# A change to a kernel

A Trainium2 kernel in Tile. Each change is traced through the code before it is run; then its result is given, and at the end why.

## The inputs

From the reference program:

~~~python
D_MODEL = 1024
BATCH = 1
SEQ = 256
DEPTH = 2
N_MIXERS = 2
A_CONFIGS = ((128, 1), (512, 4), (2048, 16))
A_GROUPS = len(A_CONFIGS)
A_HEADS = 16
A_HEAD_DIM = D_MODEL // A_HEADS
A_WIDTH = A_HEADS * A_HEAD_DIM
N_BUCKETS = 32
MAX_DISTANCE = 2048
B_HEADS = 4
B_DK = D_MODEL // 2 // B_HEADS
B_DV = D_MODEL // B_HEADS
B_QK = B_HEADS * B_DK
B_V = B_HEADS * B_DV
B_GATE_RANK = 16
B_TAU = 16.0
B_CHUNK = 64
B_IN = 2 * B_QK + B_V + B_GATE_RANK + B_V
D_FF = 2816
CONV_W = 3
EPS = 1e-6
NEG_INF = -1e30
N_A = (DEPTH + 1) // 2
N_B = DEPTH // 2
kernel_name = "hybrid_dilated_gla_convffn"
_drawn_inputs = setup_inputs
def setup_inputs(seed: int = 0) -> dict:
    key = jax.random.key(seed)
    ks = jax.random.split(key, 24)
    f32 = jnp.float32
    nrm = lambda k, shape, s: jax.random.normal(k, shape, f32) * s
    D = D_MODEL
    return {
        "x": nrm(ks[0], (BATCH, SEQ, D), 1.0),
        "c": nrm(ks[1], (BATCH, D), 1.0),
        "w_in_a": nrm(ks[2], (N_A, D, A_GROUPS * 3 * A_WIDTH), D ** -0.5),
        "w_out_a": nrm(ks[3], (N_A, A_WIDTH, D), A_WIDTH ** -0.5),
        "rel_bias": nrm(ks[4], (N_BUCKETS, A_GROUPS * A_HEADS), 0.5),
        "w_in_b": nrm(ks[5], (N_B, D, B_IN), D ** -0.5),
        "w_gate_b": nrm(ks[6], (N_B, B_GATE_RANK, B_QK), B_GATE_RANK ** -0.5),
        "b_gate_b": nrm(ks[7], (N_B, B_QK), 0.1),
        "gnorm_b": 1.0 + nrm(ks[8], (N_B, B_DV), 0.02),
        "w_out_b": nrm(ks[9], (N_B, B_V, D), B_V ** -0.5),
        "norm_mix": 1.0 + nrm(ks[10], (DEPTH, D), 0.02),
        "norm_ffn": 1.0 + nrm(ks[11], (DEPTH, D), 0.02),
        "w_ada": nrm(ks[12], (DEPTH, D, 6 * D), 0.5 * D ** -0.5),
        "b_ada": nrm(ks[13], (DEPTH, 6 * D), 0.02),
        "w_up": nrm(ks[14], (DEPTH, D, 2 * D_FF), D ** -0.5),
        "conv_w": nrm(ks[15], (DEPTH, CONV_W, 2 * D_FF), CONV_W ** -0.5),
        "conv_b": nrm(ks[16], (DEPTH, 2 * D_FF), 0.02),
        "w_down": nrm(ks[17], (DEPTH, D_FF, D), D_FF ** -0.5),
        "norm_final": 1.0 + nrm(ks[18], (D,), 0.02),
    }
def setup_inputs(seed=0):
    import zlib
    import numpy as np
    out = dict(_drawn_inputs(seed))
    spreads = {}
    factors = {'b_gate_b': 6.001,
     'gnorm_b': 8.0,
     'norm_mix': 6.756,
     'norm_ffn': 6.659,
     'conv_b': 6.834,
     'norm_final': 2.894}
    for name, (base, spread) in spreads.items():
        noise = np.random.default_rng([zlib.crc32(name.encode()), seed]).standard_normal(out[name].shape)
        drawn = base * np.exp(spread * noise) if base else spread * noise
        out[name] = __import__('jax').numpy.asarray(drawn.astype(out[name].dtype))
    for name, factor in factors.items():
        out[name] = (out[name] * factor).astype(out[name].dtype)
    return out
~~~

## The kernel

This version passes the check below. Parts that the changes do not touch are left out, as marked.

~~~python
import math
from contextlib import ExitStack, contextmanager
import numpy as np
import concourse.bass as bass
import concourse.tile as tile
from concourse import mybir
from concourse.masks import make_identity
from concourse._compat import with_exitstack
F32 = mybir.dt.float32
EXP_LN = "natural_log_exp_and_others"
F32R = mybir.dt.float32r
U32 = mybir.dt.uint32
AF = mybir.ActivationFunctionType
ALU = mybir.AluOpType
P = 128
D = 1024
T = 256
KT = D // P
E = 64
NPAIR = 8
NG = 3
FF = 2816
NFF = FF // P
NH_B = 4
CH = 64
EPS = 1e-6
NEG = -1e30
CONFIGS = ((128, 1), (512, 4), (2048, 16))
N_BUCKETS = 32
MAX_DISTANCE = 2048
ROWS = ((0, 512), (2, 128), (1, 128))
NROW = 768
KEYS = T + 2 * CH
C_BADA = 0
C_NMIX = C_BADA + 96
C_NFFN = C_NMIX + 16
C_NFIN = C_NFFN + 16
C_BG = C_NFIN + 8
C_GN = C_BG + 4
C_CW = C_GN + 2
C_CB = C_CW + 2 * 3 * 44
C_END = C_CB + 2 * 44
ADA_ORDER = [x for kt in range(KT) for x in ((0, kt), (1, kt))]
# ... lines 44 to 47 left out
def trunk(ctx: ExitStack, tc: tile.TileContext, I, out):
    nc = tc.nc
    PSUM = bass.MemoryType.PSUM
    const = ctx.enter_context(tc.tile_pool(name="const", bufs=1))
    state = ctx.enter_context(tc.tile_pool(name="state", bufs=1))
    wraw = ctx.enter_context(tc.tile_pool(name="wraw", bufs=4))
    wspl = ctx.enter_context(tc.tile_pool(name="wspl", bufs=3))
    tmp = ctx.enter_context(tc.tile_pool(name="tmp", bufs=3))
    psum = ctx.enter_context(tc.tile_pool(name="psum", bufs=2, space=PSUM))
    dram = ctx.enter_context(tc.tile_pool(name="dram", bufs=1, space=bass.MemoryType.DRAM))
    cycle = iter("pstspsts" * 1000)
    def bank(name="ps", tag=None):
        tag = tag or next(cycle)
        return psum.tile([P, 512], F32, tag=tag, name=name, bufs={"p": 2, "s": 4, "t": 2}[tag])
    mm = nc.tensor.matmul
    def exp_ln_after(last):
        with tc.issue_after(last.ins):
            nc.scalar.preload_act_table_set(EXP_LN)
    c_row = wspl.tile([P, 2048], F32, tag="whi", name="c_row")
    nc.scalar.dma_start(c_row[:1, :D], I["c"])
    x_all = state.tile([P, KT, T], F32, name="x_all")
# ... lines 69 to 71 left out
    small = const.tile([P, C_END], F32, name="small")
    nc.scalar.dma_start(small[:, :C_CW], I["small"][:, :C_CW])
    tab = const.tile([16, NG * N_BUCKETS], F32, name="tab")
    nc.scalar.dma_start(tab, I["rel_bias"])
    def col(at):
        return small[:, at : at + 1]
    ones_d = const.tile([P, P], F32, name="ones_d")
    nc.vector.memset(ones_d, 1.0 / D)
    ones_r = const.tile([P, P], F32R, name="ones_r")
    nc.vector.tensor_copy(ones_r, ones_d)
    eps = const.tile([P, 1], F32, name="eps")
    nc.vector.memset(eps, EPS)
    ident = const.tile([P, P], F32, name="ident")
    make_identity(nc, ident)
    one_b = const.tile([P, 32], F32, name="one_b")
    def scale_terms(sub):
        at = C_BADA + 24 * sub + 8
        b = small[:, at : at + 96].rearrange("p (l k) -> p l k", l=2)[:, :, 0:KT]
        g = small[:, (C_NMIX, C_NFFN)[sub] :][:, 0:16].rearrange("p (l k) -> p l k", l=2)
        return nc.vector.scalar_tensor_tensor(one_b[:, 16 * sub : 16 * sub + 16].rearrange("p (l k) -> p l k", l=2), b, 1.0, g,
                                              op0=ALU.add, op1=ALU.mult)
    @contextmanager
    def behind(*those):
        with ExitStack() as st:
            for i in those:
                st.enter_context(tc.issue_after(i.ins))
            yield
    def keep_warm(n, ps=None):
        ps = bank("warm", "p") if ps is None else ps
        for i in range(n):
            i = mm(ps[:, :P], ones_d, ones_d, start=True, stop=True)
        return i
    keep_warm(4)
    c_bc = const.tile([P, D], F32, name="c_bc")
    sq = wspl.tile([P, 2048], F32, tag="wlo", name="sq").rearrange("p (k t) -> p k t", k=KT)
# ... lines 107 to 116 left out
    def ada_chunk(l, n):
        raw = wraw.tile([P, 2048], F32, tag="raw", name="ada_raw")
        nc.sync.dma_start(raw, I["w_ada"][l, n])
        return modulation(raw, l, n)
    def modulation(raw, l, n, order=(0, 1), between=None):
        first = ()
        for s in order:
            piece, kt = ADA_ORDER[2 * n + s]
            dot = tmp.tile([P, 1], F32, tag="dot", name="dot", bufs=4)
# ... lines 126 to 129 left out
            m = state.tile([P, 1], F32, tag=f"mod{l}{piece}{kt}", name="mod")
# ... lines 131 to 143 left out
    def split(src, n, dmas=1, after=((), ()), late=(), low=()):
        raw = wraw.tile([P, 2048], F32, tag="raw", name="raw")
# ... lines 146 to 148 left out
        hi = wspl.tile([P, 2048], F32R, tag="whi", name="whi")
        lo = wspl.tile([P, 2048], F32R, tag="wlo", name="wlo")
# ... lines 151 to 159 left out
    def split_halves(src):
        raw = wraw.tile([P, 2048], F32, tag="raw", name="raw")
        nc.sync.dma_start(raw, src)
        hi = wspl.tile([P, 2048], F32R, tag="whi", name="whi")
        lo = wspl.tile([P, 2048], F32R, tag="wlo", name="wlo")
        own = [slice(D * i, D * i + D) for i in range(2)]
        def cast(i):
            return nc.scalar.copy(hi[:, own[i]], raw[:, own[i]])
        def low(i):
            return nc.vector.tensor_tensor(lo[:, own[i]], raw[:, own[i]], hi[:, own[i]].bitcast(F32), op=ALU.subtract)
        return (hi, lo), cast, low
    def mm3(ps, a, b, start, stop):
        mm(ps, a[0], b[0], start=start, stop=False)
        mm(ps, a[0], b[1], start=False, stop=False)
        return mm(ps, a[1], b[0], start=False, stop=stop)
    def hpart(name, dt, n=KT):
        return [state.tile([P, T], dt, tag=f"{name}{k}", name=name) for k in range(n)]
    norm_ops = []
    def rstd_of(squares, n=D, tag=None, between=None):
# ... lines 179 to 186 left out
        ln = tmp.tile([P, T], F32, tag="ln", name="ln", bufs=2)
        nc.scalar.activation(ln, ps[:, :T], AF.Ln, bias=eps[:, 0:1], scale=D / n)
        r = tmp.tile([P, T], F32, tag="rstd", name="rstd", bufs=2)
        norm_ops[:] = a, nc.scalar.activation(r, ln, AF.Exp, scale=-0.5)
        return r
    sums = {}
    def add_square(kt):
        sq = tmp.tile([P, T], F32, tag="sq", name="sq")
        i = nc.scalar.activation(sq, x[kt], AF.Square)
        def add(part, other):
            acc = tmp.tile([P, T], F32, tag="sqacc", name="sqacc")
            last_sum[:] = [(nc.gpsimd if kt < 3 else nc.vector).tensor_tensor(acc, sums[part], other, op=ALU.add)]
            sums[part] = acc
# ... lines 200 to 209 left out
    def shift(pool, columns):
        pad = pool.tile([P, columns], F32, tag=f"pad{len(pads)}", name="pad")
        pads.append(pad)
# ... lines 213 to 216 left out
    def by_residue(ap):
        return ap.rearrange("p (i r) -> p r i", r=4)
    def in_order(ap):
        return ap.rearrange("p (r i) -> p i r", r=4)
    def grouped(ap):
        return ap.rearrange("p (r i) -> p r i", r=4)
    def as_tokens(ap):
        return ap.rearrange("p (i r) -> p i r", r=4)
    chain = {}
    squared = [None, None]
    def normed(l, sub, r, kt):
        xr = tmp.tile([P, T], F32, tag="xr", name="xr")
        a, sh = mod[l, 3 * sub + 1, kt], mod[l, 3 * sub, kt]
        nc.vector.scalar_tensor_tensor(xr, x[kt], a[:, 0:1], r, op0=ALU.mult, op1=ALU.mult)
        hi, lo = h_hi[kt][:, :], h_lo[kt][:, :]
        i = nc.scalar.activation(hi, xr, AF.Identity, bias=sh[:, 0:1])
        j = nc.vector.scalar_tensor_tensor(
            lo, xr, sh[:, 0:1], hi.bitcast(F32), op0=ALU.add, op1=ALU.subtract
        )
        chain[kt] = chain[7] = i, j
        return h_hi[kt], h_lo[kt]
    early_all = state.tile([P, KT, T + 16], F32, name="early_x")
    early_x = [early_all[:, kt, :] for kt in range(KT)]
    last_x, last_sum = [None, None], []
    def shift_columns(l, sub):
        with behind(*chain[7]):
            for kt in range(KT):
                nc.scalar.copy(early_x[kt][:, T : T + 1], mod[l, 3 * sub, kt])
    sixth = [None]
    def scale(l, sub, kt):
        i = nc.scalar.mul(early_x[kt][:, 0:T], x[kt], mod[l, 3 * sub + 1, kt][:, 0:1])
        if kt == 5:
            sixth[:1] = [i]
    def load_early(src):
        early = wraw.tile([P, 2048], F32, tag="raw", name="raw")
        nc.sync.dma_start(early[:, 0 : KT * P], src[:, 0 : KT * P])
        return early
    def all_normed(l, sub, tag, early):
        ps = bank("early", tag)
        def products(tiles):
            for kt in tiles:
                mm(ps[:, 0 : T + 1], early[:, P * kt : P * kt + P], early_x[kt][:, 0 : T + 1],
                   start=(kt == 0), stop=(kt == KT - 1))
# ... lines 260 to 263 left out
        def whole(out):
            dot = tmp.tile([P, 1], F32, tag="dot", name="dot", bufs=4)
            nc.scalar.copy(dot, ps[:, T : T + 1])
            nc.vector.tensor_tensor(out, ps[:, 0:T], r, op=ALU.mult)
            nc.scalar.activation(out, out, AF.Identity, bias=dot[:, 0:1])
            return out
        return [normed(l, sub, r, kt) for kt in range(KT)], whole
    def residual(l, sub, kt, ps):
        g = mod[l, 3 * sub + 2, kt]
        with behind(*(last_sum if kt == 7 else ())):
            i = last_x[kt // 7] = nc.vector.scalar_tensor_tensor(x[kt], ps, g[:, 0:1], x[kt], op0=ALU.mult, op1=ALU.add)
        if kt < 6:
            squared[1] = i
    def parts(w, at, n=P):
        return w[0][:, at : at + n], w[1][:, at : at + n]
    rows_d = dram.tile([16, NROW], F32, name="rows_d")
    at_pool = tc.tile_pool(name="att", bufs=2)
    att = at_pool.__enter__()
    shift(att, 24)
    rows = att.tile([16, NROW], F32, tag="pt", name="rows")
    nc.gpsimd.memset(rows, NEG)
    for at, step, n, entry, entry_step in _bias_runs():
# ... lines 286 to 289 left out
    def load_bias(u):
        r, both = rows_d[:, :], []
        for hh in range(2):
            b = att.tile([P, KEYS + 2], F32, tag=f"bias{hh}", name="bias")
            at = r.offset + (2 * u + hh) * NROW
            for odd in range(2):
                own = slice(CH * odd, CH * odd + CH)
                nc.gpsimd.dma_start(b[own, 2 * CH :], bass.AP(r.tensor, at + odd, [[4, CH], [1, T + 2]]))
                last_bias[0] = nc.gpsimd.dma_start(b[own, 0 : 2 * CH].rearrange("p (g x) -> p g x", g=2),
                                  bass.AP(r.tensor, at + 512, [[1, CH], [P, 2], [1, CH]]))
            both.append(b[:, :])
        return both
# ... lines 302 to 318 left out
    def load(kt):
        chunk = rooms[0] if kt % 2 else wraw.tile([P, 2048], F32, tag="raw", name="ada_raw")
        for c in (slice(D, 2 * D), slice(0, D)) if kt < 4 else (slice(0, 2 * D),):
            nc.sync.dma_start(chunk[:, c], I["w_ada"][0, kt][:, c])
        raw = wraw.tile([P, 2048], F32, tag="raw", name="raw")
        for c in pieces if kt < 4 else (slice(0, 15 * P),):
            last_load[0] = nc.sync.dma_start(raw[:, c], I["w0"][kt][:, c])
        raw0.append(raw)
        w0.append([wspl.tile([P, 2048], F32R, tag=f"w{part}", name=f"w{part}") for part in ("hi", "lo")])
        return chunk
    def dots(kt, between=None):
        chunk = load(kt)
        with behind(on_dve[0], on_act[0]):
            on_act[0] = modulation(chunk, 0, kt, (1, 0), between)
        on_dve[0] = last_dot[0]
    def scaled(kt):
        xr[kt] = tmp.tile([P, T], F32, tag="xr", name="xr")
        with behind(on_dve[0]):
            on_dve[0] = nc.vector.scalar_tensor_tensor(xr[kt], x[kt], mod[0, 1, kt][:, 0:1], r, op0=ALU.mult, op1=ALU.mult)
    def shifted(kt):
        with behind(on_act[0]):
            on_act[0] = nc.scalar.activation(h_hi[kt][:, :], xr[kt], AF.Identity, bias=mod[0, 0, kt][:, 0:1])
    def rest_of(kt):
        with behind(on_dve[0]):
            on_dve[0] = nc.vector.scalar_tensor_tensor(h_lo[kt][:, :], xr[kt], mod[0, 0, kt][:, 0:1], h_hi[kt][:, :].bitcast(F32),
                                                       op0=ALU.add, op1=ALU.subtract)
        chain[kt] = chain[7] = on_act[0], on_dve[0]
        h.append((h_hi[kt], h_lo[kt]))
    def cast(kt, half):
        c = pieces[half]
        with behind(on_act[0]):
            on_act[0] = nc.scalar.copy(w0[kt][0][:, c], raw0[kt][:, c])
    def low(kt, half):
        c = pieces[half]
        with behind(on_dve[0]):
            on_dve[0] = nc.vector.tensor_tensor(w0[kt][1][:, c], raw0[kt][:, c], w0[kt][0][:, c].bitcast(F32), op=ALU.subtract)
    def tile_of(kt):
        def first_cast(last):
            on_act[0] = last
            cast(kt, 0)
            return on_act[:1]
        dots(kt, first_cast)
        scaled(kt)
        shifted(kt)
        cast(kt, 1)
# ... lines 364 to 380 left out
    def next_ada():
        if rest:
            ada_chunk(*rest.pop(0))
    here = rest[:18]
    del rest[:18]
    def room_load(i):
        l, n = here[i]
        nc.gpsimd.dma_start(rooms[i % 2], I["w_ada"][l, n])
    called = iter(range(len(here)))
    def room_ada():
        i = next(called)
        modulation(rooms[i % 2], *here[i])
        if i + 2 < len(here):
            room_load(i + 2)
        elif i % 2:
            nc.gpsimd.dma_start(x_all, I["xT"])
# ... lines 397 to 413 left out
    def maxima(s, bias):
        m = tmp.tile([P, 16], F32, tag="m", name="m")
        prob = [att.tile([P, KEYS + 2], F32, tag="prob", name="prob", bufs=6) for _ in range(4)]
        for i in range(4):
            h, b = i // 2, bias[i % 2]
            n = KEYS + 2 * h
            back = bass.AP(b.tensor, b.offset + n - 1, [b.ap[0], [-1, n]])
            last_max[0] = nc.vector.tensor_tensor_reduce(
                prob[i][:, 0:n], s[i][:, 0:n], back,
                op0=ALU.add, op1=ALU.max, scale=1.0, scalar=-3e38, accum_out=m[:, i : i + 1],
            )
        return prob, m
    def probabilities(prob, m):
        normed_p = []
        for h in range(2):
# ... lines 429 to 434 left out
            for i in (2 * h, 2 * h + 1):
                f = m[:, 12 + i : 13 + i]
                pn = att.tile([P, KEYS], F32, tag="pn", name="pn", bufs=4)
# ... lines 438 to 440 left out
        return normed_p, att.tile([P, 4, KEYS], F32, tag="pt", name="pt")
    pt_copy, kept = [None], [None, None]
    def turn(tiles, normed_p, pt):
        for i in tiles:
            t = bank("t", "ttss"[i])
            for j in range(3):
                c = slice(P * j, P * j + P)
                last = nc.tensor.transpose(t[:, c], normed_p[i][:, c], ident)
            pt_copy[0] = nc.scalar.copy(pt[:, i, :], t[:, 0:KEYS])
        return last
    def outputs(u, v, pt):
        po = bank("po", "t")
        for n in range(2):
            for hh, e in ((1, heads[1]), (0, heads[0])):
                mm(po[e, :T].rearrange("p (a b) -> p a b", a=2), v[n][:, e], pt[:, hh::2, P * n : P * n + P], start=(n == 0), stop=False)
        for r in range(4):
            for hh, e in enumerate(heads):
                at = P * (r % 2) + P + E * hh
                last = mm(po[e, CH * r : CH * r + CH], v[r // 2][:, at : at + E],
                   pt[:, r // 2 * 2 + hh, T + CH * (r % 2) : T + CH * (r % 2) + CH], start=False, stop=(r == 3))
        hi = att.tile([P, T], F32R, tag=f"ohi{u}", name="ohi", bufs=1)
        lo = att.tile([P, T], F32R, tag=f"olo{u}", name="olo", bufs=1)
        src, hv, lv = in_order(po[:, :T]), as_tokens(hi), as_tokens(lo)
        nc.scalar.copy(hv, src)
        nc.vector.tensor_tensor(lv, src, hv.bitcast(F32), op=ALU.subtract)
        o_hi.append(hi)
        o_lo.append(lo)
        return last
    def evacuate(q, k, g, pq, pk):
        if g:
            i = nc.scalar.mul(q[g], pq, 0.125)
            return i, nc.vector.tensor_copy(k[g], pk)
        qh, ql = q[0]
        pk = in_order(pk)
        kh, kl = (as_tokens(z[:, 0:T]) for z in k[0])
        nc.scalar.mul(qh, pq, 0.125)
        i = nc.scalar.copy(kh, pk)
        nc.vector.scalar_tensor_tensor(ql, pq, 0.125, qh.bitcast(F32), op0=ALU.mult, op1=ALU.subtract)
        return i, nc.vector.tensor_tensor(kl, pk, kh.bitcast(F32), op=ALU.subtract)
    def by_group(v, pv):
        copy = nc.scalar.copy
        top, low = slice(0, CH), slice(CH, P)
        copy(v[top, 0 : 2 * P], pv[top, 0 : 2 * P])
        copy(v[low, :].rearrange("p (g x) -> p g x", g=3)[:, ::2, :], pv[low, 0 : 3 * P].rearrange("p (g x) -> p g x", g=3)[:, ::2, :])
        copy(v[low, P : 2 * P], pv[top, 2 * P : 3 * P])
        copy(v[top, 2 * P : 3 * P], pv[low, P : 2 * P])
    def new_qk():
        q = [[att.tile([P, T], F32R, tag=f"q0{i}", name="q") for i in range(2)]]
        k = [[att.tile([P, T + 2], F32R, tag=f"k0{i}", name="k") for i in range(2)]]
        for z in k[0]:
            nc.gpsimd.memset(z[:, T:].bitcast(F32), 0.0)
        for g in (1, 2):
            q.append(att.tile([P, T], F32, tag=f"q{g}", name="q"))
            k.append(att.tile([P, T], F32, tag=f"k{g}", name="k"))
        return q, k
    def values(u, half, pv, after=(), low=()):
        with behind(*chain[7]):
            w = split(I["wv"][u - 1, half], 1536, after=(after, after), low=low, late=low)
        for k4 in range(4):
            kt = 4 * half + k4
            wv = parts(w, 384 * k4, 384)
            for t in range(2):
                ht = [y[:, P * t : P * t + P] for y in h[kt]]
                end = mm3(pv[t][:, :384], ht, wv, kt == 0, kt == KT - 1)
        return end
    def queries(u, g, *qk):
        pq, pk, middle, end = raw_queries(u, g, after=pt_copy[:1] if (u, g) == (3, 0) else ())
        kept[:] = evacuate(*qk, g, pq, pk)
        with behind(kept[1]):
            room_ada()
        return middle, end
    def raw_queries(u, g, tag="p", low=(), by_parts=False, after=()):
        w = split(I["wqk"][u - 2, g], 2048, low=low, late=low, after=(after, after))
        pqk = bank("pqk", tag)
# ... lines 515 to 530 left out
    def by_groups(pv):
        v = [att.tile([P, NG * P], F32, tag=f"v{t}", name="v") for t in range(2)]
        for n in range(2):
            by_group(v[n], pv[n])
        return v
# ... lines 536 to 540 left out
    last = [warm]
    def products(kt, part, pieces):
        w, y = w0[kt][part == 2], h[kt][part == 1]
        s, e = part == kt == 0, part == 2 and kt == KT - 1
        with behind(*last):
            for piece in pieces:
                if piece == 1:
                    for t in range(2):
                        i = mm(pv[t][:, : NG * P], y[:, P * t : P * t + P], w[:, 6 * P : 9 * P], start=s, stop=e)
                    continue
                at, ps = ((0, pqk0), None, (9 * P, pqk1))[piece]
                for j in ((2, 3, 4, 5, 0, 1), (), range(6))[piece]:
                    i = mm(ps[j], w[:, at + P * j : at + P * j + P], y, start=s and j % 2 == 0, stop=e and j % 2 == 1)
        last[0] = i
    for part in range(3):
# ... lines 556 to 572 left out
    left = [evacuate(*qk, g, pqk[2 * g], pqk[2 * g + 1])
            for qk, pqk, g in ((qk0, pqk0, 1), (qk0, pqk0, 2), (qk0, pqk0, 0), (qk1, pqk1, 0), (qk1, pqk1, 1), (qk1, pqk1, 2))]
    pq, pk, middle, end = raw_queries(2, 0, tag="t", low=left[2][1:], by_parts=True)
    with behind(left[-1][0], left[-3][0]):
        v0 = by_groups(pv)
# ... lines 578 to 582 left out
        s, last = scores(*qk0)
# ... lines 584 to 593 left out
    before = probabilities(*raised)
    bias1 = load_bias(1)
    with behind(end):
        s, last = scores(*qk1)
    raised = maxima(s, bias1)
    for u in range(2, NPAIR):
# ... lines 600 to 608 left out
        with behind(middle):
            turn((0, 1), *before)
        with behind(end):
            turned = turn((2, 3), *before)
        first = pt_copy[:1] if u == 2 else ()
        if u == 2:
            turned_pt, before = before[1], probabilities(*raised)
        middle, end = queries(u, 2, *qk)
        if u == 2:
            with behind(end):
                outputs(0, v0, turned_pt)
                turn((0, 1), *before)
        pv = [bank("pv", "p") for _ in range(2)]
        end = values(u, 0, pv, after=first)
        if u == 2:
            with behind(end):
                turned = turn((2, 3), *before)
        if u < NPAIR - 1:
            end = values(u, 1, pv)
# ... lines 628 to 635 left out
        before = probabilities(*maxima(s, bias))
    def between(n, kt):
        if (n, kt) == (0, 3):
            turn((0, 1), *before)
        elif (n, kt) == (0, 6):
            turn((2, 3), *before)
        elif (n, kt) == (1, 3):
            outputs(NPAIR - 1, v, before[1])
    in_order_of = {}
    def project(src, o_of, l, sub, between=None, first_w=()):
# ... lines 646 to 648 left out
        def tile_of(n):
            ps = [bank("py", ("sppt" if between else "ppst")[n])] * 2
            if n == 3:
                ps[1] = bank("py", "s")
            if n < len(first_w):
                return first_w[n], ps
            if n == 0:
                return split(src[n], 2048, after=(kept[:1], kept[:1])), ps
            if n == 2 and first_w:
                return split(src[n], 2048, after=(in_order_of["act"],) * 2, low=in_order_of["dve"], late=in_order_of["dve"]), ps
            return split(src[n], 2048, low=last_max if n == 1 else ()), ps
        def products(n, w, ps, order):
            for kt, i in order:
                with behind(*(ends[n - 2 :][:1] if (n, kt) == (2, 2) else ends[:1] if first_w and n == 1 else ())):
                    e = mm3(ps[i][:, T * i : T * i + T], parts(w, 2 * P * kt + P * i), o_of(kt),
                            kt == 0 and (n == 3 or i == 0), kt == KT - 1 and (n == 3 or i == 1))
                if between and i == 1 and n < 2:
                    with behind(e):
                        between(n, kt)
            return e
        def leave(n, ps):
            for i in range(2):
                residual(l, sub, 2 * n + i, ps[i][:, T * i : T * i + T])
                add_square(2 * n + i)
                scale(l, 1, 2 * n + i)
        order = [(kt, i) for kt in range(KT) for i in range(2)]
        first = []
        if between:
            first = [tile_of(n) for n in range(2)]
            for n in range(2):
                products(n, *first[n], order[:-2])
        for n in range(4):
            w, ps = first[n] if n < len(first) else tile_of(n)
            if n == 3:
                order.sort(key=lambda x: x[1])
            ends.append(products(n, w, ps, order[-2:] if n < len(first) else order))
            if n == 3:
                early = load_early(I["w_up"][l, 0])
            leave(n, ps)
            if n < len(first):
                with behind(*last_pn):
                    next_ada()
# ... lines 691 to 699 left out
    def ffn(l, early):
# ... lines 701 to 704 left out
        with tc.tile_pool(name=f"ffn{l}", bufs=2) as pool:
            shift(pool, 16)
            g_hi = [pool.tile([P, T], F32R, tag=f"ghi{i}", name="ghi", bufs=1) for i in range(NFF)]
            g_lo = [pool.tile([P, T], F32R, tag=f"glo{i}", name="glo", bufs=1) for i in range(NFF)]
            shift(pool, 8)
            level = {kt: [pool.tile([P, T], F32R, tag=f"lv{kt}{s}", name="lv", bufs=1) for s in range(2)] for kt in (6, 7)}
            for i in range(NFF):
# ... lines 712 to 716 left out
                if i == 0:
                    pab, pab1 = bank("pab", "t"), bank("pab")
                    for kt in range(KT):
                        mm3(pab[:, :T], parts(w_early[0], P * kt), h[kt], kt == 0, kt == KT - 1)
                        for s in range(2):
                            mm3(pab1[:, T * s : T * s + T], parts(w_early[1], 2 * P * kt + P * s), h[kt],
                                kt == 0 and s == 0, kt == KT - 1 and s == 1)
                    with behind(*chain[5]):
                        pu = [whole(pool.tile([P, T], F32, tag="u", name="u")), pab[:, :T]]
                elif i == 1:
                    pu = [pab1[:, :T], pab1[:, T:]]
                else:
# ... lines 729 to 732 left out
                    for kt in range(KT):
                        hk = level.get(kt, h[kt]) if i in (2, 12) else h[kt]
                        for s in range(2):
                            mm3(pu[s], parts(w, 2 * P * kt + P * s), hk, kt == 0 and s == 0, kt == KT - 1 and s == 1)
                ab = []
                for s in range(2):
                    f = i + NFF * s
                    cw = [col(C_CW + 132 * l + 44 * j + f) for j in range(3)]
                    r = pool.tile([P, T], F32, tag=f"r{s}", name="r")
# ... lines 742 to 748 left out
                sa = pool.tile([P, T], F32, tag="sa", name="sa")
                silu = nc.scalar.activation(sa, ab[0], AF.Silu)
                g32 = pool.tile([P, T], F32, tag="g32", name="g32")
                nc.vector.tensor_tensor(g32, sa, ab[1], op=ALU.mult)
                nc.scalar.copy(g_hi[i], g32)
                last_g = nc.vector.tensor_tensor(g_lo[i], g32, g_hi[i].bitcast(F32), op=ALU.subtract)
                if l == 0 and i % 5 == 4 and i < 20:
                    with behind(*chain[7]):
                        next_ada()
# ... lines 758 to 760 left out
            for f2 in range(0, KT, 2):
# ... lines 762 to 770 left out
                for f in range(2):
                    residual(l, 1, f2 + f, pd[f][:, :T])
                    add_square(f2 + f)
                    if l == 0:
                        scale(1, 0, f2 + f)
                    if l == 1 and f2 + f < KT - 1:
                        nc.scalar.mul(x[f2 + f], x[f2 + f], col(C_NFIN + f2 + f))
                    if l == 0 and f2 < 6:
                        with behind(last_g):
                            next_ada()
        return early
    early = ffn(0, early)
    gl_pool = tc.tile_pool(name="gla", bufs=1)
    gla = gl_pool.__enter__()
    def gt(shape, name, dt=F32, bufs=1, tag=None):
        return gla.tile(shape, dt, tag=tag or name, name=name, bufs=bufs)
# ... lines 787 to 791 left out
    PARTS = ((0, 1), (1, NH_B - 1))
    keep = gt([P, 4 * T], "keep", tag="D1")[:, : (NH_B - 1) * T]
    nc.gpsimd.memset(keep, 1.0)
    nc.gpsimd.memset(keep.rearrange("p (n c) -> p n c", c=CH)[:, :, 0:1], 0.0)
    with behind(*sixth):
        w_first = split(I["w_v_b"][0], 2048, late=last_x[1:])
    h, whole = all_normed(1, 0, "t", early)
    early_q = gt([P, T], "early_q")
    causal = gt([P, 2, P], "causal")
    nc.sync.dma_start(causal, I["causal"])
    w_g = gt([P, 512], "w_g", F32R)
    w_gate = gt([P, 512], "w_gate", tag="keys", bufs=2)
# ... lines 804 to 807 left out
    def log_gates():
        raw = wraw.tile([P, 2048], F32, tag="raw", name="raw")[:, :D]
        nc.sync.dma_start(raw, I["w_glr"])
        w_gl = wspl.tile([P, 2048], F32R, tag="whi", name="whi")[:, :D]
# ... lines 812 to 816 left out
        for kt in range(KT):
            for part in range(2):
                mm(ps[:, :T], w_gl[:, P * kt : P * kt + P], h[kt][part], start=(kt == part == 0), stop=(kt == KT - 1 and part == 1))
        glr = gt([P, T], "glr", F32R)
        nc.vector.tensor_copy(glr, ps[:, :T])
# ... lines 822 to 824 left out
    last_gate, last_e = [None], [None]
    def gates_of(first, n, glr, after=()):
        def new(name, tag, columns=n * T):
            room = 4 * T if (tag, first) == ("D", 1) else columns
            return gt([P, room], name, tag=f"{tag}{min(first, 1)}")[:, :columns]
        nz = new("nz", "A")
        for i in range(n):
            hd = first + i
            ps = bank("z", "sstt"[hd])
            with behind(last_gate[0]):
                last_gate[0] = mm(ps[:, :T], w_g[:, P * hd : P * hd + P], glr, start=True, stop=True)
            with behind(*after):
                last_nz = nc.scalar.activation(nz[:, T * i : T * i + T], ps[:, :T], AF.Identity,
# ... lines 838 to 846 left out
        nc.vector.tensor_tensor_scan(cs, keep[:, : n * T], sp, 0.0, op0=ALU.mult, op1=ALU.add)
        cs3 = cs.rearrange("p (n c) -> p n c", c=CH)
        last = cs3[:, :, CH - 1 : CH]
        dl = new("dl", "C")
        nc.vector.tensor_tensor(dl.rearrange("p (n c) -> p n c", c=CH), cs3,
                                last.to_broadcast([P, 4 * n, CH]), op=ALU.subtract)
        def decays():
            e_d, e_q, e_k = (new(name, t) for name, t in (("e_d", "D"), ("e_q", "A"), ("e_k", "B")))
            dec = new("dec", "dec", 4 * n)
            with behind(last_e[0]):
                last_e[0] = nc.scalar.activation(e_d, dl, AF.Exp, scale=1.0 / 16)
            with behind(last_e[0]):
                nc.scalar.activation(e_k, cs, AF.Exp, scale=1.0 / 16)
                last_e[0] = nc.scalar.activation(e_q, cs, AF.Exp, scale=-1.0 / 16)
            nc.scalar.activation(dec, last.rearrange("p n c -> p (n c)"), AF.Exp, scale=-1.0 / 16)
            return e_q, e_k, e_d, dec
# ... lines 863 to 888 left out
    for kt in range(2):
        with behind(*chain[7]):
            level[kt] = [gt([P, T], f"lv{kt}{part}", F32R) for part in range(2)]
            for to, part in zip(level[kt], h[kt]):
                nc.scalar.copy(to, part)
    run = [None]
    def in_turn(products):
        with behind(*(run if run[0] else ())):
            run[0] = products()
    def key_weights(hd):
        after = ([last_nz], [last_log], last_e)[hd] if hd < 3 else ()
        return split(I["w_qk_b"][hd][:, KT * P :] if hd == 0 else I["w_qk_b"][hd], KT * P if hd == 0 else 2048, after=(after, after))
    def keyed(hd, w, between=None):
        pqk = bank("pqk", "ttpp"[hd])
        pq, pk = (early_q, pqk[:, :T]) if hd == 0 else (pqk[:, :T], pqk[:, T:])
        def products(tiles):
            for kt in tiles:
                hk = level.get(kt, h[kt])
                if hd:
                    mm3(pq, parts(w, 2 * P * kt), hk, kt == 0, False)
                i = mm3(pk, parts(w, (1 + (hd > 0)) * P * kt + (hd > 0) * P), hk, kt == hd == 0, kt == KT - 1)
            return i
        if between:
            in_turn(lambda: products((0, 2, 3, 4)))
            between()
            in_turn(lambda: products((1, 5, 6, 7)))
        else:
            in_turn(lambda: products(range(KT)))
        return pq, pk
    def decayed(hd, pq, pk):
        part = min(hd, 1)
        e_q, e_k, e_d, dec = gates[part]
        c = slice(T * (hd - PARTS[part][0]), T * (hd - PARTS[part][0]) + T)
        q_t = gt([P, T], "q_t", bufs=4)
        keys = gt([P, 2 * T], "keys", bufs=2)
        k_t, k_d = keys[:, :T], keys[:, T:]
        nc.vector.tensor_tensor(k_d, pk, e_d[:, c], op=ALU.mult)
        nc.vector.tensor_tensor(k_t, pk, e_k[:, c], op=ALU.mult)
        nc.vector.scalar_tensor_tensor(q_t, pq, P ** -0.5, e_q[:, c], op0=ALU.mult, op1=ALU.mult)
        return q_t, k_t, k_d
    last_st, kv_copy = [None], [None]
    def masked(tag, *two):
        turned, pa = bank("kdt", tag), bank("a", tag)
        kd = gt([P, 2 * T], "kdT", bufs=2)
        a_t = [gt([P, 2, P], "a_t", bufs=4) for _ in two]
        halves = [(i, t, slice(T * i + P * t, T * i + P * t + P)) for i in range(2) for t in range(2)]
        for to in a_t:
            nc.gpsimd.memset(to, 0.0)
        def products():
            for i, t, c in halves:
                nc.tensor.transpose(turned[:, c], two[i][2][:, P * t : P * t + P], ident)
            for i, t, c in halves:
                own = slice(P * t, P * t + P)
                last = mm(pa[:, c], two[i][1][:, own], two[i][0][:, own], start=True, stop=True)
            return last
        in_turn(products)
        nc.scalar.copy(kd, turned)
        for i in range(2):
            nc.vector.copy_predicated(a_t[i], causal.bitcast(U32), pa[:, T * i : T * i + T].rearrange("p (a b) -> p a b", a=2))
        return kd, a_t
    def states(first, kd):
        kv = [bank("kv", tag) for tag in ("s", "s", "t" if first else "s")]
        def products():
            for i in range(2):
                for n in range(3):
                    t, r = n // 2, slice(CH * (n % 2), CH * (n % 2) + CH)
                    last = mm(kv[n][:, T * i : T * i + T], kd[r, T * i + P * t : T * i + P * t + P],
                              v[t][r, T * (first + i) : T * (first + i) + T], start=True, stop=True)
            return last
        in_turn(products)
        st = [gt([P, 2 * T], f"st{n}") for n in range(3)]
        kv_copy[0] = nc.scalar.copy(st[0], kv[0])
        for n in (1, 2):
            for i in range(2):
                part = min(first + i, 1)
                at = 4 * (first + i - PARTS[part][0]) + n
                c = slice(T * i, T * i + T)
                last_st[0] = nc.vector.scalar_tensor_tensor(st[n][:, c], st[n - 1][:, c], gates[part][3][:, at : at + 1], kv[n][:, c],
                                                            op0=ALU.mult, op1=ALU.add)
        return st
    def outputs(first, two, a_t, st):
        po = [bank("o", "s") for _ in range(2)]
        def products():
            for i in range(2):
                for et in range(2):
                    ev = slice(T * (first + i) + P * et, T * (first + i) + P * et + P)
                    for t in range(2):
                        mm(po[i][:, T * et + P * t : T * et + P * t + P], v[t][:, ev], a_t[i][:, t, :],
                           start=(et == t == 0), stop=False)
            for i in range(2):
                for et in range(2):
                    for n in range(1, 4):
                        c = slice(CH * n, CH * n + CH)
                        last = mm(po[i][:, T * et + CH * n : T * et + CH * n + CH],
                                  st[n - 1][:, T * i + P * et : T * i + P * et + P], two[i][0][:, c],
                                  start=False, stop=(et == 1 and n == 3))
            return last
        in_turn(products)
        sq = gt([P, 4 * T], "osq", tag="D1").rearrange("p (i e t) -> p i e t", i=2, e=2)
        for i in range(2):
            nc.scalar.activation(sq[:, i, :, :], po[i].rearrange("p (e t) -> p e t", e=2), AF.Square)
        acc = gt([P, 2 * T], "oacc", tag="keys", bufs=2).rearrange("p (i t) -> p i t", i=2)
        nc.vector.tensor_tensor(acc, sq[:, :, 0, :], sq[:, :, 1, :], op=ALU.add)
        return po, acc
    o_n = []
    def normed_outputs(first, po, acc):
        ms = bank("ms", "t")
        two = gt([P, 4 * T], "osq2", F32R, tag="D1").rearrange("p (j i t) -> p j i t", j=2, i=2)
        with behind(*last_st, kv_copy[0]):
            nc.scalar.copy(two[:, 0, :, :], acc)
            nc.vector.tensor_tensor(two[:, 1, :, :], acc, two[:, 0, :, :].bitcast(F32), op=ALU.subtract)
        def products():
            for j in range(2):
                last = mm(ms, ones_r, two[:, j, :, :].rearrange("p i t -> p (i t)"), start=(j == 0), stop=(j == 1))
            return last
        in_turn(products)
        ln, rr = (gt([P, 2 * T], nm, tag="kdT", bufs=2) for nm in ("oln", "orstd"))
        nc.scalar.activation(ln, ms, AF.Ln, bias=eps[:, 0:1], scale=D / 256)
        norm_ops[1] = nc.scalar.activation(rr, ln, AF.Exp, scale=-0.5)
        for i in range(2):
            on = gt([P, 2 * T], "on", tag=f"st{i}" if first else f"on{i}").rearrange("p (e t) -> p e t", e=2)
            for et in range(2):
                last_on = nc.vector.scalar_tensor_tensor(on[:, et, :], po[i][:, T * et : T * et + T], col(C_GN + et), rr[:, T * i : T * i + T],
                                               op0=ALU.mult, op1=ALU.mult)
            o_n.append(on)
        return last_on
    r_g = []
    def gate(n, w, between=None):
        pr = bank("pr", "p")
        tiles = ((0, 2, 3, 4), (1, 5, 6, 7))
        def products(part):
            for kt in tiles[part]:
                for s in range(2):
                    i = mm3(pr[:, T * s : T * s + T], parts(w, 2 * P * kt + P * s), level.get(kt, h[kt]),
                            kt == 0 and s == 0, kt == KT - 1 and s == 1)
            return i
        in_turn(lambda: products(0))
# ... lines 1026 to 1034 left out
    def then(engine, make):
        with behind(*in_order_of.get(engine, ())):
            in_order_of[engine] = [make()]
    def silu(n):
        then("act", lambda: nc.scalar.activation(r_g[n], r_g[n] if n < 2 else pr_g[n], AF.Silu))
    def gated(n):
        for et in range(2):
            on = o_n[n][:, et, :]
            then("dve", lambda: nc.vector.tensor_tensor(on, on, r_g[n][:, et, :], op=ALU.mult))
    def high(n):
        for et in range(2):
            then("act", lambda: nc.scalar.copy(o[2 * n + et][0], o_n[n][:, et, :]))
    def rest_of_output(n):
        for et in range(2):
            hi, lo = o[2 * n + et]
            then("dve", lambda: nc.vector.tensor_tensor(lo, o_n[n][:, et, :], hi.bitcast(F32), op=ALU.subtract))
    late = {}
    def first_masked():
        late["kd01"], late["a01"] = masked("s", *two)
    def second_masked():
        late["kd23"], late["a23"] = masked("t", *two[2:])
    def last_outputs():
        late["on01"] = normed_outputs(0, *late["o01"])
        late["o23"] = outputs(2, two[2:], late["a23"], late["st23"])
    def last_norm():
        late["on23"] = normed_outputs(2, *late["o23"])
# ... lines 1061 to 1069 left out
    gates.append(other_decays())
    two = [decayed(0, *keyed(0, w[0]))]
    pqk = keyed(1, w[1])
    two.append(decayed(1, *pqk))
    pqk = keyed(2, w[2], first_masked)
    w = key_weights(3)
    two.append(decayed(2, *pqk))
    st01 = states(0, late["kd01"])
    pqk = keyed(3, w)
    w = split(I["w_r_b"][0], 2048)
    with behind(last_lo[0]):
        two.append(decayed(3, *pqk))
    gate(0, w, second_masked)
    w = split(I["w_r_b"][1], 2048)
    late["o01"] = outputs(0, two[:2], late["a01"], st01)
    late["st23"] = states(2, late["kd23"])
    gate(1, w, last_outputs)
# ... lines 1087 to 1122 left out
    ffn(1, early)
    halves = [slice(P * t, P * t + P) for t in range(2)]
    y_ps = [[bank("y") for _ in range(2)] for _ in halves]
    ps = bank("ms")
    nc.vector.tensor_scalar(x[7], x[7], col(C_NFIN + 7), None, op0=ALU.mult)
    def turned(tiles):
        for kt in tiles:
            for t, own in enumerate(halves):
                i = nc.tensor.transpose(y_ps[t][kt // 4][:, P * (kt % 4) : P * (kt % 4) + P], x[kt][:, own], ident)
        return i
    def mean_square(parts):
        for part in parts:
            for t, own in enumerate(halves):
                i = mm(ps[:, 2 * t : 2 * t + 2], sums[part][:, own], ones_d[:, 0:2], start=(part == t == 0), stop=(part == t == 1))
        return i
    with behind(last_pd[0]):
        last = mean_square([0])
    with behind(last):
        last = turned(range(2))
    with behind(last):
        last = mean_square([1])
    with behind(last):
        turned(range(2, KT))
    ln = tmp.tile([P, 4], F32, tag="m", name="ln")
    nc.scalar.activation(ln, ps[:, 0:4], AF.Ln, bias=eps[:, 0:1])
    r = tmp.tile([P, 4], F32, tag="m", name="rstd")
    nc.scalar.activation(r, ln, AF.Exp, scale=-0.5)
    y = wspl.tile([P, 2048], F32, tag="whi", name="y")
    for half in range(2):
        for t, own in enumerate(halves):
            c = slice(512 * half, 512 * half + 512)
            d = y[:, D * t : D * t + D][:, c]
            if t:
                nc.vector.tensor_scalar(d, y_ps[t][half], r[:, 2:3], None, op0=ALU.mult)
            else:
                nc.scalar.mul(d, y_ps[t][half], r[:, 0:1])
            (nc.sync if t or not half else nc.scalar).dma_start(out[own, c], d)
def _bias_runs():
    runs, exact, base = [], N_BUCKETS // 2, 0
    for g, size in ROWS:
# ... lines 1163 to 1169 left out
        ok = (dist >= 0) & (dist <= window) & (dist % dilation == 0) & (dist < T)
        at = [int(j) for j in np.flatnonzero(ok)]
        step, i = at[1] - at[0], 0
        while i < len(at):
            here = [int(bucket[j]) for j in at[i:]]
            for by in sorted({0, max(here[min(1, len(here) - 1)] - here[0], 0)}, reverse=True):
                n = 1
                while n < len(here) and here[n] - here[n - 1] == by:
                    n += 1
                if n > 2 or by == 0:
                    break
            runs.append((base + at[i], step, n, N_BUCKETS * g + here[0], by))
            i += n
        base += size
    return runs
def _laid_out(a):
    A = {}
    def vec(v):
        return v.reshape(-1, P).T
# ... lines 1189 to 1211 left out
    def pairs(w):
        n = w.shape[1] // 256
        return w.reshape(KT, P, n, 256).transpose(2, 1, 0, 3).reshape(n, P, 2048)
# ... lines 1215 to 1229 left out
    A["w_gate"] = np.tile(np.pad(a["w_gate_b"][0], ((0, 16), (0, 0))), (4, 1))
    s, t = np.arange(P)[:, None], np.arange(P)[None, :]
    A["causal"] = np.stack([(s // CH == t // CH) & (s <= t)] * 2, axis=1).astype(np.float32)
    return {k: np.ascontiguousarray(v) for k, v in A.items()}
def build(arrays):
    import concourse.bacc as bacc
    nc = bacc.Bacc("TRN2", target_bir_lowering=False, num_devices=1, dynamic_dma_scratch_size=4096)
    I = {
        k: nc.dram_tensor(f"in_{k}", v.shape, mybir.dt.from_np(v.dtype), kind="ExternalInput").ap()
        for k, v in arrays.items()
    }
    out = nc.dram_tensor("out_y", (T, D), F32, kind="ExternalOutput").ap()
    with tile.TileContext(nc, schedule_with_timeline_sim=True) as tc:
        trunk(tc, I, out)
    return nc
def kernel(**inputs):
    from concourse.bass_utils import run_bass_kernel_spmd
    arrays = _laid_out({k: np.asarray(v) for k, v in inputs.items()})
    nc = build(arrays)
    r = run_bass_kernel_spmd(nc, [{f"in_{k}": v for k, v in arrays.items()}], core_ids=[0])
    y = r.results[0]["out_y"]
    return np.ascontiguousarray(y.reshape(1, T, D))
~~~

## The check

Each version is built for the chip and then run in the instruction-level simulator with its race detector on. The run must end, and the outputs must be finite and agree with the reference within bounds. A version can fail by a data race, a semaphore race, a deadlock, NaN or inf, wrong values, a read of memory that it has not written, or a refusal by the build. The simulator fills memory that was never written with NaN and refuses most reads of bytes that still belong to an earlier tile. Tile gives a tile its slot at its first write; tiles of one tag take their slots in the order in which the code first writes them, while other ready work may be reordered; a deadlock over slots is found when the kernel is built.

## Change 1, to the kernel above

~~~diff
--- before.py
+++ after.py
@@ -927,6 +927,7 @@
         nc.vector.scalar_tensor_tensor(q_t, pq, P ** -0.5, e_q[:, c], op0=ALU.mult, op1=ALU.mult)
         return q_t, k_t, k_d
     last_st, kv_copy = [None], [None]
+    sides = [slice(CH * odd, CH * odd + CH) for odd in range(2)]
     def masked(tag, *two):
         turned, pa = bank("kdt", tag), bank("a", tag)
         kd = gt([P, 2 * T], "kdT", bufs=2)
@@ -938,21 +939,23 @@
             for i, t, c in halves:
                 nc.tensor.transpose(turned[:, c], two[i][2][:, P * t : P * t + P], ident)
             for i, t, c in halves:
-                own = slice(P * t, P * t + P)
-                last = mm(pa[:, c], two[i][1][:, own], two[i][0][:, own], start=True, stop=True)
+                for to in sides:
+                    own, at = (slice(z + to.start, z + to.stop) for z in (P * t, c.start))
+                    last = mm(pa[to, at], two[i][1][:, own], two[i][0][:, own], start=True, stop=True)
             return last
         in_turn(products)
         nc.scalar.copy(kd, turned)
         for i in range(2):
-            nc.vector.copy_predicated(a_t[i], causal.bitcast(U32), pa[:, T * i : T * i + T].rearrange("p (a b) -> p a b", a=2))
+            for to in sides:
+                from_pa = pa[to, T * i : T * i + T].rearrange("p (a b) -> p a b", a=2)[:, :, to]
+                nc.vector.copy_predicated(a_t[i][to, :, to], causal[to, :, to].bitcast(U32), from_pa)
         return kd, a_t
     def states(first, kd):
         kv = [bank("kv", tag) for tag in ("s", "s", "t" if first else "s")]
         def products():
-            for i in range(2):
-                for n in range(3):
-                    t, r = n // 2, slice(CH * (n % 2), CH * (n % 2) + CH)
-                    last = mm(kv[n][:, T * i : T * i + T], kd[r, T * i + P * t : T * i + P * t + P],
+            for i, n in ((0, 0), (0, 1), (1, 0), (1, 1), (0, 2), (1, 2)):
+                t, r = n // 2, slice(CH * (n % 2), CH * (n % 2) + CH)
+                last = mm(kv[n][:, T * i : T * i + T], kd[r, T * i + P * t : T * i + P * t + P],
                               v[t][r, T * (first + i) : T * (first + i) + T], start=True, stop=True)
             return last
         in_turn(products)
@@ -969,19 +972,24 @@
     def outputs(first, two, a_t, st):
         po = [bank("o", "s") for _ in range(2)]
         def products():
-            for i in range(2):
-                for et in range(2):
-                    ev = slice(T * (first + i) + P * et, T * (first + i) + P * et + P)
-                    for t in range(2):
-                        mm(po[i][:, T * et + P * t : T * et + P * t + P], v[t][:, ev], a_t[i][:, t, :],
-                           start=(et == t == 0), stop=False)
+            for et in range(2):
+                for t in range(2):
+                    for turn in range(2):
+                        for to in sides:
+                            for i in range(2):
+                                own = sides[(i + turn) % 2]
+                                ev = T * (first + i) + P * et + to.start
+                                at = T * et + P * t + own.start
+                                mm(po[i][to, at : at + CH], v[t][own, ev : ev + CH], a_t[i][own, t, own],
+                                   start=(et == t == turn == 0), stop=False)
             for i in range(2):
                 for et in range(2):
                     for n in range(1, 4):
                         c = slice(CH * n, CH * n + CH)
-                        last = mm(po[i][:, T * et + CH * n : T * et + CH * n + CH],
-                                  st[n - 1][:, T * i + P * et : T * i + P * et + P], two[i][0][:, c],
-                                  start=False, stop=(et == 1 and n == 3))
+                        for to in sides:
+                            at = T * i + P * et + to.start
+                            last = mm(po[i][to, T * et + CH * n : T * et + CH * n + CH], st[n - 1][:, at : at + CH], two[i][0][:, c],
+                                      start=False, stop=(et == 1 and n == 3))
             return last
         in_turn(products)
         sq = gt([P, 4 * T], "osq", tag="D1").rearrange("p (i e t) -> p i e t", i=2, e=2)
~~~

### Trace

1. The hunks in order.
- Hunk 1 adds `sides`, the slices 0:64 and 64:128, inside `trunk` before `masked`.
- Hunk 2, in `masked`, replaces four 128x128 score products in `pa` by eight 64x64 products on the diagonal blocks. It also splits each `copy_predicated` into two, over the 64x64 blocks of `a_t`, `causal` and `pa`.
- Hunk 2 also covers `states`, where it changes only the loop order over (i, n). `kv[0..2]`, `kd` and `v` are used with the same slices.
- Hunk 3, in `outputs` (the one taking `first`), turns 128-row products into 64-row, 64-column ones on `po[i]`, with a new start condition. It also splits each state product into two 64-column halves.
- No pool, tag, tile shape or DMA changes.

2. Names. `sides` uses `CH` = 64 and is bound before any call of `masked` or `outputs`. In `products` of `masked`, `own, at = (slice(...) for z in (P * t, c.start))` is unpacked at once, so the generator sees the current `to`. The loop variable `to` in `masked` itself was last an entry of `a_t`; the later `for to in sides` rebinds it, and the nested `products` has its own. The loop variable `turn` in `outputs` is local to `products`, so the attention function `turn` keeps its name. No name is read before it is bound.

3. Score products, by hand. For i=0, t=0, c = 0:128: side 0 gives own = 0:64, at = 0:64, written to `pa[0:64, 0:64]`. Side 1 gives own = 64:128, at = 64:128, written to `pa[64:128, 64:128]`. Middle trip i=0, t=1: c starts at 128, so own = 128:192 and 192:256, and at is the same. Last, i=1, t=1, side 1: own = 192:256, at = 448:512, within the 512 columns of the bank. Stationary is `k_t[:, own]`, K=128, M=64; moving is `q_t[:, own]`, N=64. Output row s is the key and column the query, as before. Start partitions 0 and 64 are legal column tiles by the Trainium skill's tensor engine page (0/32/64/96).

4. Can a `start=True` in one block damage another? By the PSUM page, the flag clears the bits of the bank over the written quadrants, not the data. Each block is a single product with `stop=True`; nothing accumulates in `pa`. Blocks already written keep their values.

5. Is an unwritten block of `pa` now read? The off-diagonal blocks are no longer written. `from_pa` is `pa[to, T*i : T*i+T]` viewed as [64, 2, 128] and cut `[:, :, to]`. For i=1, side 1 that is rows 64:128, columns 320:384 and 448:512. Step 3 wrote those with (t=0, side 1) at 256+64 = 320 and (t=1, side 1) at 448. For i=0, side 0 the columns are 0:64 and 128:192, also written. Every column read was written, so the NaN question ends here.

6. The predicated copy's operands. Output `a_t[i][to, :, to]`, mask `causal[to, :, to].bitcast(U32)` and data are all [64, 2, 64] starting at the same partition, 0 or 64, so no cross-quadrant SBUF pair arises. The bitcast keeps the element size and the last step is 1. One operand is in PSUM, within the limit of one tensor input for VectorE. `causal` is `(s // CH == t // CH) & (s <= t)`: it is zero off the diagonal blocks, so the skipped blocks were never copied. `nc.gpsimd.memset(to, 0.0)` still zeroes the whole of `a_t`, including the lower triangles inside each block. `a_t` holds the same values as before.

7. `states`. The old order was (0,0),(0,1),(0,2),(1,0),(1,1),(1,2); the new one is (0,0),(0,1),(1,0),(1,1),(0,2),(1,2): the same six pairs. First writes to `kv` remain kv[0], kv[1], kv[2], so slots of tag "s" are taken in the same sequence. Each product is complete in itself. Row 0:64 products go to kv[0] and kv[2], row 64:128 products to kv[1]; no bank receives two row tiles. `last` is now (1,2), as before. This change is equivalent.

8. `outputs`, coverage. et=0, t=0, turn=0: side 0, i=0: own = 0:64, `po[0][0:64, 0:64]`, v rows 0:64, `a_t[0][0:64, 0, 0:64]`. i=1: own = 64:128, `po[1][0:64, 64:128]`. Side 1 does the same on partitions 64:128, with ev moved by 64. turn=1 exchanges own. Middle trip, et=0, t=1, turn=1, i=0: at = 128+64 = 192. Last, et=1, t=1, turn=1, i=1: own = 0:64, at = 256+128+0 = 384. All 512 columns by both sides are covered once. The dropped cross-chunk terms multiply zero blocks of `a_t` (step 6), so sums agree.

9. Start bits in `po`. Does a second start clear a partial sum? Starts happen only at et=t=turn=0: for each i, one on partitions 0:64 and one on 64:128. Those are different quadrants, so neither clears the other's bits. The next products in each quadrant pair write fresh columns whose bits are clear and overwrite. The state products then come on columns 64:256 and 320:512 with bits set and accumulate. Example: n=3, et=1 gives columns 448:512, written in step 8. Columns 0:64 and 256:320 take only the intra-chunk term. `stop` falls on both sides at et=1, n=3. The split state product uses `st[n-1][:, at:at+64]`, at = T*i + P*et + to.start, last 256+128+64 = 448, inside 512. Values hold.

10. Row tiles. The PSUM page warns that two TensorE writes from different row tiles into one bank × quadrant, in flight together, raise a collision, and Tile gives two TensorE instructions queue order only. The issue sequence is: po0 rows-low side 0; po1 rows-high side 0; po0 low side 1; po1 high side 1; then turn=1: po0 high side 0; po1 low side 0; and so on. Neighbours in a pair use different banks. The first opposite-row write to po0, side 0 comes four products after the first; it uses array tile (high, side 0), which the second product occupied. That product starts after the first, and the tensor page says matmuls start and complete in program order, so the second's stream also separates the first and fifth. The third and fifth share bank po0 but not a quadrant; the measured collision is per quadrant, though AWS's wording speaks of the whole bank. At the next t, turn=0 again follows turn=1 with the same spacing. The order keeps same-quadrant writes apart; whether the detector takes the stricter reading is the remaining doubt.

11. From 64-row to 128-row products: the state products use all rows, overlapping every array tile, and completion is in program order. Their first target, `po[0][0:64, 64:128]`, follows the finished accumulation in the queue.

12. Slots and cycles. First writes of `po` remain po[0] then po[1], now closer together; tag "s" has 4 buffers. Before `outputs(0, ...)`, the "s" banks of `states(0)` are released by `kv_copy` and the `st` operations, which depend on neither `po`. In `states(2)` two "s" banks and one "t" are needed while two `po` are held: 2 + 2 = 4. `in_turn` still chains each group to the previous group's last product. No new wait closes a cycle.

13. Weighing. The arithmetic, bits, written regions and slot order all close. The riskiest new access is the alternate-row-tile write to `po[i][to, at : at + CH]`. It is closed by `own = sides[(i + turn) % 2]`, which puts neighbouring row tiles into different banks, together with program-order completion. A bank conflict found by a strict detector is the main alternative. The forecast is that the version passes.

Verdict before the run: it passes the check (chance of passing: 77 in 100).

### Result

The version failed with a data race.

~~~text
PsumBankConflict: PSUM bank conflict (core 0): PE WRITE(o_6919) and the earlier PE WRITE(o_6919) both use PSUM bank 6, partitions 0-31, and nothing orders them: the earlier instruction is PE instruction #4106 and engine PE is only synchronized with PE instructions through #4045. PSUM collision: two Tensor Engine matmuls from different row tiles (stationary operands at SBUF partitions 0 and 64, tiling mode 64x64) write the same PSUM bank quadrant (partitions 0-63 and 0-63) without ordering. The PE array runs different row tiles of one tiling mode concurrently; on trn2 this is NRT error 1004 (PSUM_COLLISION) at 4 or more fp32 columns per matmul and silently wrong sums at 1-2 columns.
Prior Instruction I-6921 :  PE Matmult out=[dt.float32@o_6919_set:[[512, 64], [1, 64]]] in=[dt.float32@a_t_6699_set:[[256, 64], [1, 64]], dt.float32@v0_6532_set:[[1024, 64], [1, 64]]] start_tensor_calc=True stop_tensor_calc=False tile_size=(64, 64) tile_position=(0, 0) 
Current Instruction I-6925 :  PE Matmult out=[dt.float32@o_6919_set+64:[[512, 64], [1, 64]]] in=[dt.float32@a_t_6699_set+16448:[[256, 64], [1, 64]], dt.float32@v0_6532_set+65536:[[1024, 64], [1, 64]]] start_tensor_calc=False stop_tensor_calc=False tile_size=(64, 64) tile_position=(64, 0) 
~~~

## Trying a fix

Step 10 found the hazard and relied on issue spacing. I-6921 and I-6925 are products one and five: stationary rows 0 and 64, both in `po[0]`, bank 6, partitions 0-63. Queue order does not order row tiles of one tiling mode in one bank quadrant; in this fix each needs its own bank, so `po` is indexed by `own`.

~~~diff
--- before.py
+++ after.py
@@ -978,8 +978,9 @@
                         for to in sides:
                             for i in range(2):
-                                own = sides[(i + turn) % 2]
+                                side = (i + turn) % 2
+                                own = sides[side]
                                 ev = T * (first + i) + P * et + to.start
-                                at = T * et + P * t + own.start
-                                mm(po[i][to, at : at + CH], v[t][own, ev : ev + CH], a_t[i][own, t, own],
+                                at = T * i + P * et + CH * t
+                                mm(po[side][to, at : at + CH], v[t][own, ev : ev + CH], a_t[i][own, t, own],
                                    start=(et == t == turn == 0), stop=False)
             for i in range(2):
@@ -989,11 +990,14 @@
                         for to in sides:
                             at = T * i + P * et + to.start
-                            last = mm(po[i][to, T * et + CH * n : T * et + CH * n + CH], st[n - 1][:, at : at + CH], two[i][0][:, c],
-                                      start=False, stop=(et == 1 and n == 3))
+                            z = T * i + P * et + CH * (n // 2)
+                            last = mm(po[n % 2][to, z : z + CH], st[n - 1][:, at : at + CH], two[i][0][:, c],
+                                      start=False, stop=(i == et == 1 and n > 1))
             return last
         in_turn(products)
-        sq = gt([P, 4 * T], "osq", tag="D1").rearrange("p (i e t) -> p i e t", i=2, e=2)
-        for i in range(2):
-            nc.scalar.activation(sq[:, i, :, :], po[i].rearrange("p (e t) -> p e t", e=2), AF.Square)
+        osq = gt([P, 4 * T], "osq", tag="D1")
+        sq = osq.rearrange("p (i e t) -> p i e t", i=2, e=2)
+        for side in range(2):
+            nc.scalar.activation(osq.rearrange("p (x s c) -> p x s c", s=2, c=CH)[:, :, side, :],
+                                 po[side].rearrange("p (x c) -> p x c", c=CH), AF.Square)
         acc = gt([P, 2 * T], "oacc", tag="keys", bufs=2).rearrange("p (i t) -> p i t", i=2)
         nc.vector.tensor_tensor(acc, sq[:, :, 0, :], sq[:, :, 1, :], op=ALU.add)
@@ -1017,6 +1021,9 @@
             on = gt([P, 2 * T], "on", tag=f"st{i}" if first else f"on{i}").rearrange("p (e t) -> p e t", e=2)
             for et in range(2):
-                last_on = nc.vector.scalar_tensor_tensor(on[:, et, :], po[i][:, T * et : T * et + T], col(C_GN + et), rr[:, T * i : T * i + T],
-                                               op0=ALU.mult, op1=ALU.mult)
+                for side in range(2):
+                    to, by = (z.rearrange("p (t s c) -> p t s c", s=2, c=CH)[:, :, side, :] for z in (on[:, et, :], rr[:, T * i : T * i + T]))
+                    at = T * i + P * et
+                    src = po[side][:, at : at + P].rearrange("p (t c) -> p t c", c=CH)
+                    last_on = nc.vector.scalar_tensor_tensor(to, src, col(C_GN + et), by, op0=ALU.mult, op1=ALU.mult)
             o_n.append(on)
         return last_on
~~~

Rows 0:64 now write only `po[0]` and rows 64:128 only `po[1]`; 2 * 2 * 2 * 64 = 512 columns fill each bank, with one start per bank and column half. State products and both readers follow the same layout. The banks and tags stay the same. Remaining risks are the move from 64-row to 128-row products in one bank, both banks being held until all normed outputs are read, and a left-out reader of `po`; all look small. Chance of passing: 84 in 100.

The patched version passed the check.

The pass confirms that the fault was the meeting of both row tiles of the 64x64 products in one bank quadrant, since the row split itself stays. It also shows that the check lets the 128-row state products follow into both banks; the patched version was not run on a chip. The patch cures the fault and keeps the small products. It gives up the early release of `po[0]`, since both banks now serve both values of i, and it makes eight `scalar_tensor_tensor` operations of four in `normed_outputs`. "each needs its own bank" is stricter than the message, which names a bank quadrant; AWS's wording on the PSUM page does speak of the whole bank, and a separate bank satisfies both.

## Why change 1 failed

The rule that decides is on the Trainium skill's PSUM page: two TensorE writes from different row tiles of one tiling mode must not meet in one bank × quadrant, and software has to order them. Disjoint columns do not help. Before the change `v[t][:, ev]` and `a_t[i][:, t, :]` used all 128 rows, so `po` had no second row tile.

On a chip the PSUM page reports error 1004 for such overlaps. Whether a spacing of four products still overlaps is unclear: not run.

The trace in hindsight. Step 10 went wrong. It found the exact pair, first and fifth product, then closed it with "The order keeps same-quadrant writes apart". It took program-order completion, plus the second product sharing the fifth's array tile, for ordering.

The tensor engine page does say that matmuls start and complete in program order, but it also shows tiles about 4 ns apart running concurrently. Starting and completing in order does not by itself keep two products from overlapping, and the check accepts no queue order here.

The step also put its leftover doubt in the wrong place, on the whole-bank wording for the third and fifth products, while the reported pair shares its partitions. Step 13 repeated the closure: different banks for neighbours do nothing for the product four places later. Step 11 overstates too: a state product uses all rows but only 64 columns of the array, so it overlaps the array tiles of one column half, not every tile.

The printed `po[i][to, at : at + CH]` shows it: bank and partitions do not depend on `turn`, while the rows in `own` do. The patched version picks the bank by the same `(i + turn) % 2` as the rows. Steps 3 to 9 recount correctly.

To carry over. When a matmul is split along its contraction rows into partial-row tiles, list for each PSUM bank × quadrant the start rows of the stationary operands. If two of one tiling mode differ without a wait or an explicit drain between them, neither a queue spacing such as the four products here nor disjoint columns passes this check.
